# A change to a kernel

A Trainium2 kernel in Tile for eight cores. Each change is traced through the code before it is run; then its result is given, and at the end why.

## The inputs

From the reference program:

~~~python
D_MODEL = 2048
BATCH = 1
SEQ = 256
DEPTH = 2
N_MEM = 256
N_A_LAYERS = DEPTH // 2
N_B_LAYERS = DEPTH - N_A_LAYERS
GLA_HEADS = 4
GLA_DK = D_MODEL // 8
GLA_DV = 3 * D_MODEL // 16
GLA_QK_WIDTH = GLA_HEADS * GLA_DK
GLA_V_WIDTH = GLA_HEADS * GLA_DV
GLA_GATE_RANK = 16
GLA_GATE_TAU = 16.0
GLA_CHUNK = 64
FOX_HEADS = 12
FOX_HEAD_DIM = D_MODEL // 16
FOX_WIDTH = FOX_HEADS * FOX_HEAD_DIM
FOX_BLOCK = 128
MEM_HEADS = 4
MEM_HEAD_DIM = D_MODEL // 16
MEM_WIDTH = MEM_HEADS * MEM_HEAD_DIM
A_MIX_WIDTH = GLA_V_WIDTH + MEM_WIDTH
B_MIX_WIDTH = FOX_WIDTH + MEM_WIDTH
A_IN_WIDTH = 2 * GLA_QK_WIDTH + GLA_V_WIDTH + GLA_GATE_RANK + GLA_V_WIDTH + MEM_WIDTH
B_IN_WIDTH = FOX_WIDTH + MEM_WIDTH
FFN_HIDDEN = 11 * D_MODEL // 4
CONV_WIDTH = 3
EPS = 1e-6
kernel_name = 'hybrid_gla_fox_yoco_block'
_drawn_inputs = setup_float32
def setup_float32(seed: int = 0) -> dict:
    key = jax.random.key(0)
    ks = jax.random.split(key, 24)
    def nrm(k, shape, scale):
        return jax.random.normal(k, shape, jnp.float32) * scale
    out_scale = (2.0 * DEPTH) ** -0.5
    return {
        'x': nrm(ks[0], (BATCH, SEQ, D_MODEL), 1.0),
        'mem': nrm(ks[1], (BATCH, N_MEM, D_MODEL), 1.0),
        'norm_mix': 1.0 + nrm(ks[2], (DEPTH, D_MODEL), 0.02),
        'norm_ffn': 1.0 + nrm(ks[3], (DEPTH, D_MODEL), 0.02),
        'norm_mem': 1.0 + nrm(ks[4], (D_MODEL,), 0.02),
        'norm_final': 1.0 + nrm(ks[5], (D_MODEL,), 0.02),
        'mem_w_kv': nrm(ks[6], (DEPTH, D_MODEL, 2 * MEM_WIDTH), D_MODEL ** -0.5),
        'gla_w_in': nrm(ks[7], (N_A_LAYERS, D_MODEL, A_IN_WIDTH), D_MODEL ** -0.5),
        'gla_w_gate_up': nrm(ks[8], (N_A_LAYERS, GLA_GATE_RANK, GLA_QK_WIDTH), GLA_GATE_RANK ** -0.5),
        'gla_b_gate': 1.0 + nrm(ks[9], (N_A_LAYERS, GLA_QK_WIDTH), 0.5),
        'gla_norm': 1.0 + nrm(ks[10], (N_A_LAYERS, GLA_V_WIDTH), 0.02),
        'gla_w_out': nrm(ks[11], (N_A_LAYERS, A_MIX_WIDTH, D_MODEL), A_MIX_WIDTH ** -0.5 * out_scale),
        'fox_kv_norm': 1.0 + nrm(ks[12], (D_MODEL,), 0.02),
        'fox_w_kv': nrm(ks[13], (D_MODEL, 2 * FOX_WIDTH + FOX_HEADS), D_MODEL ** -0.5),
        'fox_b_f': 3.0 + nrm(ks[14], (FOX_HEADS,), 1.0),
        'fox_w_in': nrm(ks[15], (N_B_LAYERS, D_MODEL, B_IN_WIDTH), D_MODEL ** -0.5),
        'fox_w_out': nrm(ks[16], (N_B_LAYERS, B_MIX_WIDTH, D_MODEL), B_MIX_WIDTH ** -0.5 * out_scale),
        'ffn_w_up': nrm(ks[17], (DEPTH, D_MODEL, 2 * FFN_HIDDEN), D_MODEL ** -0.5),
        'ffn_conv_w': nrm(ks[18], (DEPTH, CONV_WIDTH, 2 * FFN_HIDDEN), CONV_WIDTH ** -0.5),
        'ffn_conv_b': nrm(ks[19], (DEPTH, 2 * FFN_HIDDEN), 0.01),
        'ffn_w_down': nrm(ks[20], (DEPTH, FFN_HIDDEN, D_MODEL), FFN_HIDDEN ** -0.5 * out_scale),
    }
def setup_float32(seed=0):
    import zlib
    import numpy as np
    out = dict(_drawn_inputs(seed))
    spreads = {}
    factors = {'norm_mix': 4.762,
     'norm_ffn': 4.94,
     'norm_mem': 8.0,
     'norm_final': 2.743,
     'gla_norm': 8.0,
     'fox_kv_norm': 8.0,
     'ffn_conv_b': 8.0}
    for name, (base, spread) in spreads.items():
        noise = np.random.default_rng([zlib.crc32(name.encode()), seed]).standard_normal(out[name].shape)
        drawn = base * np.exp(spread * noise) if base else spread * noise
        out[name] = __import__('jax').numpy.asarray(drawn.astype(out[name].dtype))
    for name, factor in factors.items():
        out[name] = (out[name] * factor).astype(out[name].dtype)
    return out
def setup_inputs():
    return {k: jnp.asarray(v).astype(jnp.bfloat16) for k, v in setup_float32(0).items()}
~~~

## The kernel

This version passes the check below. Parts that the changes do not touch are left out, as marked.

~~~python
import contextlib
import functools
import ml_dtypes
import numpy as np
import concourse.bass as bass
from concourse import mybir
BF = mybir.dt.bfloat16
HF = mybir.dt.float16
F32 = mybir.dt.float32
AF = mybir.ActivationFunctionType
OP = mybir.AluOpType
AX = mybir.AxisListType
# ... lines 13 to 58 left out
def kernel(tc, ins, outs):
# ... lines 60 to 65 left out
    V, S, T = nc.vector, nc.scalar, nc.tensor
# ... lines 67 to 71 left out
    with ctx:
        ctx.enter_context(tc.manual_schedule())
        sb = ctx.enter_context(tc.sbuf_pool(name="sb", bufs=1))
# ... lines 75 to 77 left out
        def mm(shape, dt=F32):
            return psm.tile(shape, dt, name="mm", tag="mm")
# ... lines 80 to 83 left out
        pending = []
        def hold(ins):
            pending.append(ins)
        def wload(out, in_, **kw):
            d = nc.sync.dma_start(out=out, in_=in_, **kw)
            while pending:
                tc.add_manual_dep(d.ins, pending.pop().ins.name, SYNC, reason="behind the exchange")
            n = depth[0]
            if len(chain) >= n:
                tc.add_manual_dep(d.ins, chain[-n].ins.name, SYNC, reason="throttle")
            chain.append(d)
            return d
# ... lines 96 to 104 left out
        for hb in range(2):
# ... lines 106 to 113 left out
        S.activation(out=warm[:], in_=warm[:], func=AF.Exp)
# ... lines 115 to 135 left out
        def small_loads2():
            G.dma_start(out=fl[:], in_=flags_d[bass.ds(gpid, 1), :, :].rearrange("o p f -> p (o f)"))
            G.dma_start(out=xsl[:], in_=ins["x"][0, :, bass.ds(gpid * 256, 256)].rearrange("(b p) c -> p b c", p=128))
            for l in range(2):
                for half in range(2):
                    G.dma_start(out=cwr[l * 4:l * 4 + 3, half, :],
                                in_=ins["ffn_conv_w"][l, :, bass.ds(gpid * 704 + half * 5632, 704)])
                    G.dma_start(out=cwr[l * 4 + 3:l * 4 + 4, half, :],
                                in_=ins["ffn_conv_b"][l:l + 1, bass.ds(gpid * 704 + half * 5632, 704)])
        def small_loads3():
            G.dma_start(out=bfox[:], in_=ins["fox_b_f"][bass.ds((gpid % 6) * 2, 2)].rearrange("(o c) -> o c", o=1), cond=gpid < 6)
# ... lines 147 to 149 left out
        def norm_a1(src, nm, tag, fin=True):
            xn = wp.tile([128, 2048], HF, name="xn" + nm, tag=tag)
            ssq = sb.tile([128, 2], F32, name="ssq", tag="ssq", bufs=2)
            S.activation(out=xn[:, 0:1024], in_=src[:, 0:1024], func=AF.Square, accum_out=ssq[:, 0:1])
            V.scalar_tensor_tensor(out=xn[:, 1024:2048], in0=src[:, 1024:2048], scalar=1.0, in1=src[:, 1024:2048],
                                   op0=OP.mult, op1=OP.mult, accum_out=ssq[:, 1:2])
            r = sb.tile([128, 1], F32, name="r" + nm, tag="rstd", bufs=4)
            if fin:
                norm_r(ssq, r)
            return xn, r, ssq
        def norm_r(ssq, r):
            tot = sb.tile([128, 1], F32, name="tot", tag="tot", bufs=2)
            V.scalar_tensor_tensor(out=tot[:], in0=ssq[:, 0:1], scalar=EPS * 2048.0, in1=ssq[:, 1:2], op0=OP.add, op1=OP.add)
            nc.gpsimd.tensor_tensor(out=r[:], in0=tot[:], in1=mhalf[:], op=OP.pow)
        def norm_a2(src, st):
            xn, r, _ = st
            V.tensor_scalar(out=xn[:], in0=src[:], scalar1=r[:], scalar2=2048.0 ** 0.5, op0=OP.mult, op1=OP.mult)
# ... lines 167 to 179 left out
        def warm_pe(n):
            pz = psm.tile([128, 512], F32, name="mm", tag="mm")
# ... lines 182 to 190 left out
        def load_cols(tile, c0, src, width, nsplit, **kw):
            n = 16 // nsplit
            for g in range(nsplit):
                wload(tile[:, g * n:(g + 1) * n, c0:c0 + width],
                      src[g * n * 128:(g + 1) * n * 128, :].rearrange("(k p) c -> p k c", p=128), **kw)
        w_in = ins["gla_w_in"]
        wvo = wp.tile([128, 2, 16, 272], BF, name="wvo", tag="wa")
        load_cols(wvo[:, 0], 0, w_in[0, :, 3584:3600], 16, 1)
        load_cols(wvo[:, 0], 16, w_in[0, :, bass.ds(pid * 192 + 2048, 256)], 256, 2)
        wq0 = wp.tile([128, 16, 256], BF, name="wq0", tag="wb")
        load_cols(wq0, 0, w_in[0, :, bass.ds(head * 256, 256)], 256, 2)
        wk0 = wp.tile([128, 16, 256], BF, name="wk0", tag="wc")
        mt = [sb.tile([128, 2048], BF, name=f"mt{hb}", tag=f"evm{hb}") for hb in range(2)]
        wload(mt[0][:], ins["mem"][0, 0:128, :])
        load_cols(wk0, 0, w_in[0, :, bass.ds(head * 256 + 1024, 256)], 256, 2)
        wload(mt[1][:], ins["mem"][0, 128:256, :])
        wm = wp.tile([128, 16, 320], BF, name="wm", tag="wm")
        wmq, wmkv = wm[:, :, 0:128], wm[:, :, 128:320]
        load_cols(wm, 0, w_in[0, :, bass.ds(head * 128 + 5136, 128)], 128, 2)
        load_cols(wm, 128, ins["mem_w_kv"][0, :, bass.ds(head * 128, 128)], 128, 2)
        load_cols(wm, 256, ins["mem_w_kv"][0, :, bass.ds(pid * 64 + 512, 64)], 64, 1)
        load_cols(wvo[:, 1], 0, w_in[0, :, bass.ds(pid * 192 + 3600, 256)], 256, 2)
        wo0 = wp.tile([128, 8, 2, 256], BF, name="wo0", tag="wd")
        gw = ins["gla_w_out"]
        for g in range(2):
            wload(wo0[:, g * 4:(g + 1) * 4, 0, :],
                  gw[0, g * 768:(g + 1) * 768, :].rearrange("(r q) c -> q r c", q=192)[0:128])
        wload(wo0[0:64, :, 1, :], gw[0, 0:1536, :].rearrange("(r q) c -> q r c", q=192)[128:192])
        wload(wo0[64:128, :, 1, :], gw[0, 1536:2048, :].rearrange("(r q) c -> q r c", q=64))
        CH = [(0, 384), (384, 320)]
        def load_up_jobs(l):
            up, jobs = {}, []
            n = 2 if l else 4
            for ch, (c0, w) in enumerate(CH):
                for part in range(2):
                    t = wp.tile([128, 16, w], BF, name=f"up{l}_{ch}{part}", tag=f"up{ch}{part}")
                    src = ins["ffn_w_up"][l, :, bass.ds(pid * 704 + part * 5632 + c0, w)]
                    for k in range(0, 16, n):
                        jobs.append((t[:, k:k + n, :], src[k * 128:(k + n) * 128, :].rearrange("(k p) c -> p k c", p=128)))
                    up[ch, part] = t
            return up, jobs
        def run_jobs(jobs, n):
            for _ in range(n):
# ... lines 234 to 248 stand in the diff
        V.tensor_copy(out=gM[:], in_=ps[:])
        gT = sb.tile([128, 64], F32, name="gT")
        g_mix0, g_mix1, g_mem, g_kv = gM[:, 0:16], gM[:, 16:32], gT[:, 0:16], gT[:, 16:32]
        g_ffn = [gT[:, 32:34], gT[:, 34:36]]
# ... lines 253 to 258 left out
        isfox, ismem, selp = fl[:, 0:1], fl[:, 1:2], fl[:, 2:10]
        g_kve = sb.tile([128, 16], F32, name="g_kve")
        maskl = sb.tile([128, 2, 256], BF, name="maskl")
        cw = sb.tile([128, 11, 8], F32, name="cw")
        def prep_conv():
# ... lines 264 to 270 left out
            V.tensor_scalar(out=cw[:, 5:10, :], in0=cw[:, 5:10, :], scalar1=0.5, scalar2=None, op0=OP.mult)
            V.tensor_scalar(out=cw[64:128, 10, :], in0=cw[64:128, 10, :], scalar1=0.5, scalar2=None, op0=OP.mult)
        def prep_flags():
            V.tensor_scalar(out=g_kve[:], in0=g_kv, scalar1=isfox, scalar2=ismem, op0=OP.mult, op1=OP.add)
        def prep_mask():
            V.tensor_scalar(out=maskl[:].rearrange("p b k -> p (b k)"), in0=caus, scalar1=isfox, scalar2=None, op0=OP.mult)
        def rstd(ss, n, name):
            r = sb.tile([128, 1], F32, name=name, tag="rstd", bufs=4)
            nc.gpsimd.tensor_scalar(out=r[:], in0=ss, scalar1=EPS * n, scalar2=None, op0=OP.add)
            nc.gpsimd.tensor_tensor(out=r[:], in0=r[:], in1=mhalf[:], op=OP.pow)
            return r
        def norm_b(xn, gain, dst, hb, gs=(0, 1, 2, 3), von=(0, 2)):
            for g in gs:
                ps = mm([128, 4, 128], HF)
# ... lines 285 to 287 left out
                if g in von:
                    V.tensor_tensor(out=dst[:, g * 4:(g + 1) * 4, hb * 128:(hb + 1) * 128], in0=ps[:],
                                    in1=gain[:, g * 4:(g + 1) * 4].unsqueeze(2).to_broadcast([128, 4, 128]), op=OP.mult)
                else:
                    for j in range(4):
# ... lines 293 to 299 stand in the diff
            for m in range(2):
                for b in range(2):
                    T.transpose(ps[:, m, b, :], xsl[:, b, m * 128:(m + 1) * 128], ident)
            V.tensor_copy(out=xs[:], in_=ps[:].rearrange("p m b t -> p m (b t)"))
        class Exchange:
# ... lines 305 to 316 left out
            def send(self, tag, src, **kw):
                ev = self.ev[tag]
                inc = self.cc.remote_dma_broadcast_einops(ev[:], src, remote_sem=self.sem[tag], **kw)
                self.cc.wait_inc(self.sem[tag], inc, acquire=[ev[:]])
                return ev
        def bcast(tag, src):
            return Exchange.cur.send(tag, src, repeat="R p f -> S p R f")
        def a2a(tag, src):
            return Exchange.cur.send(tag, src, rearrange="R p S f -> S p R f")
        ctx.callback(lambda: Exchange.cur.cm.__exit__(None, None, None))
        MX = [("m0", 256, HF), ("x0", 129, F32), ("m1", 256, HF), ("x1", 129, F32)]
        def softmax_a(ps):
# ... lines 329 to 332 left out
            S.activation(out=p[:], in_=ps, func=AF.Exp, bias=nmx[:], accum_out=sume[:])
            return p, sume
        def softmax_p(ps):
            return softmax_b(softmax_a(ps))
        def softmax_b(st):
            p, sume = st
            rs = sb.tile([128, 1], F32, name="rs", tag="rs", bufs=4)
            V.reciprocal(out=rs[:], in_=sume[:])
            V.tensor_scalar(out=p[:], in0=p[:], scalar1=rs[:], scalar2=None, op0=OP.mult)
            return p
        def softmax_t(p):
            pp = sm([128, 2, 128], HF)
            for b in range(2):
                T.transpose(pp[:, b, :], p[:, b * 128:(b + 1) * 128], identh[:])
# ... lines 347 to 353 stand in the diff
        gate = sb.tile([128, 2, 256], HF, name="gate", tag="g0")
        qg = sb.tile([128, 2, 256], HF, name="qg", tag="g1")
        kg = sb.tile([128, 2, 256], HF, name="kg", tag="g2")
        vg = sb.tile([128, 2, 192], HF, name="vg")
# ... lines 358 to 360 left out
        qE = [sb.tile([128, 2, 8, 128], HF, name=f"qE{h}", tag=f"Y{h}", bufs=1) for h in range(2)]
        scr = [wp.tile([128, 5120], HF, name=f"scr{h}", tag=f"up1{h}") for h in range(2)]
# ... lines 363 to 365 left out
        msgs = [sb.tile([128, 2, 128], HF, name=f"msg{h}", tag=f"msg{h}", bufs=1) for h in range(2)]
        def ts(hb):
            return slice(hb * 128, hb * 128 + 128)
        glr = sb.tile([128, 2, 16], HF, name="glr")
        def gla_vg(hb):
            p = mm([128, 208])
            for kt in range(16):
                T.matmul(p[:], lhsT=h0[:, kt, ts(hb)], rhs=wvo[:, 0, kt, 0:208], start=kt == 0, stop=kt == 15)
            V.tensor_copy(out=glr[:, hb, :], in_=p[:, 0:16])
            S.activation(out=vg[:, hb, :], in_=p[:, 16:208], func=AF.Copy)
        def gla_gate(fill):
            pg = sm([16, 256], HF)
            for hb in range(2):
                T.transpose(pg[:, ts(hb)], glr[:, hb, :], identh[:])
            glT = sb.tile([16, 256], HF, name="glT")
            V.tensor_copy(out=glT[:], in_=pg[:])
            gp = mm([128, 2, 256])
            for hb in range(2):
                T.matmul(gp[:, hb, :], lhsT=glT[:, ts(hb)], rhs=wgu[:], start=True, stop=False)
# ... lines 385 to 387 left out
            S.activation(out=ab[:], in_=gp[:], func=AF.Abs)
            S.activation(out=ab[:], in_=ab[:], func=AF.Exp, scale=-1.0)
            S.activation(out=ab[:], in_=ab[:], func=AF.Ln, bias=1.0)
            V.scalar_tensor_tensor(out=gate[:], in0=gp[:], scalar=0.0, in1=ab[:], op0=OP.min, op1=OP.subtract)
        def gla_qk(w, dst, scale, ms=(0, 1), act=(0,)):
            for m in ms:
                p = mm([128, 256])
                for kt in range(16):
                    T.matmul(p[:], lhsT=w[:, kt, m * 128:(m + 1) * 128], rhs=h0[:, kt, 0:256], start=kt == 0, stop=kt == 15)
                if m in act:
                    S.activation(out=dst[:, m, :], in_=p[:], func=AF.Copy, scale=scale)
                else:
                    V.tensor_scalar(out=dst[:, m, :], in0=p[:], scalar1=scale, scalar2=None, op0=OP.mult)
        def gla_exp(hb):
            E = Es[hb]
            for d in range(2):
                gd = gate[:, hb, d * 128:(d + 1) * 128]
                for half in range(2):
                    pe = mm([128, 512])
# ... lines 407 to 412 left out
                    S.activation(out=E[:, d, half * 4:half * 4 + 4, :], in_=pe[:].rearrange("p (l t) -> p l t", l=4), func=AF.Exp)
            return E
        def gla_qE(hb, E):
            nq = 8 if hb == 1 else 7
            for d in range(2):
                V.tensor_tensor(out=qE[hb][:, d, 0:nq, :], in0=E[:, d, 0:nq, :],
                                in1=qg[:, d:d + 1, ts(hb)].to_broadcast([128, nq, 128]), op=OP.mult)
        def gla_kE(hb, E):
            nk = 8 if hb == 0 else 7
            for d in range(2):
                V.tensor_tensor(out=kE[hb][:, d, 0:nk, :], in0=E[:, d, 0:nk, :],
                                in1=kg[:, d:d + 1, ts(hb)].to_broadcast([128, nk, 128]), op=OP.mult)
        def gla_att(hb):
            pas = []
            for half in range(2):
                pa = sm([128, 4, 128])
                for j in range(4):
                    L = half * 4 + j
                    for d in range(2):
                        if L < 7:
                            T.matmul(pa[:, j, :], lhsT=kE[hb][:, d, L, :], rhs=qE[hb][:, d, L, :], start=d == 0, stop=d == 1)
                        else:
                            T.matmul(pa[:, j, :], lhsT=kg[:, d, ts(hb)], rhs=qg[:, d, ts(hb)], start=d == 0, stop=d == 1)
                pas.append(pa)
            return pas
        def gla_mask(hb, pas):
            attm = attms[hb]
            for half in range(2):
                V.tensor_tensor(out=attm[:, half * 4:half * 4 + 4, :], in0=pas[half][:], in1=maskt[:, half * 4:half * 4 + 4, :], op=OP.mult)
            return attm
        kdT = sb.tile([128, 2, 128], HF, name="kdT")
        def gla_state_t():
            kd = mm([128, 2, 128], HF)
            for d in range(2):
                T.transpose(kd[:, d, :], kE[0][:, d, 7, :], identh[:])
            S.activation(out=kdT[:], in_=kd[:], func=AF.Copy)
        def gla_state():
            pst = mm([128, 2, 192])
            for d in range(2):
                T.matmul(pst[:, d, :], lhsT=kdT[:, d, :], rhs=vg[:, 0, :], start=True, stop=True)
            S.activation(out=state[:], in_=pst[:], func=AF.Copy)
        def gla_o(hb, attm):
            po = mm([128, 192])
            for L in range(8):
                T.matmul(po[:], lhsT=attm[:, L, :], rhs=vg[:, hb, :], start=L == 0, stop=(L == 7 and hb == 0))
            if hb == 1:
                for d in range(2):
                    T.matmul(po[:], lhsT=qE[1][:, d, 7, :], rhs=state[:, d, :], start=False, stop=d == 1)
            junk = sb.tile([128, 192], HF, name="ojunk", tag="ojunk", bufs=2)
            S.activation(out=junk[:], in_=po[:], func=AF.Square, accum_out=oss[:, hb:hb + 1])
            V.tensor_copy(out=osb[:, hb, :], in_=po[:])
        def gla_norm(ev):
            tmp8 = sb.tile([128, 2, 8], F32, name="tmp8")
            tot = sb.tile([128, 2], F32, name="otot")
            V.tensor_tensor(out=tmp8[:], in0=ev[:].rearrange("p r h -> p h r"), in1=selp.unsqueeze(1).to_broadcast([128, 2, 8]), op=OP.mult)
            V.tensor_reduce(out=tot[:], in_=tmp8[:], axis=AX.X, op=OP.add)
            r = sb.tile([128, 2], F32, name="ro")
            V.tensor_scalar(out=tot[:], in0=tot[:], scalar1=EPS * 384.0, scalar2=None, op0=OP.add)
            nc.gpsimd.tensor_tensor(out=r[:], in0=tot[:], in1=mhalf[:].to_broadcast([128, 2]), op=OP.pow)
            for hb in range(2):
                V.tensor_scalar(out=osb[:, hb, :], in0=osb[:, hb, :], scalar1=r[:, hb:hb + 1], scalar2=0.5 * 384.0 ** 0.5,
                                op0=OP.mult, op1=OP.mult)
        def gla_og(hb):
            p = mm([128, 192])
            for kt in range(16):
                T.matmul(p[:], lhsT=h0[:, kt, ts(hb)], rhs=wvo[:, 1, kt, 0:192], start=kt == 0, stop=kt == 15)
            th = sb.tile([128, 192], HF, name="th", tag="th", bufs=2)
            S.activation(out=th[:], in_=p[:], func=AF.Tanh, scale=0.5)
            V.scalar_tensor_tensor(out=sg[:, hb, :], in0=th[:], scalar=1.0, in1=p[:], op0=OP.add, op1=OP.mult)
        def gla_msg(hb):
            msg = msgs[hb]
            og = sb.tile([128, 192], HF, name="og", tag="og", bufs=2)
            V.tensor_tensor(out=og[:], in0=osb[:, hb, :], in1=sg[:, hb, :], op=OP.mult)
# ... lines 486 to 488 left out
            V.tensor_scalar(out=msg[:, 0, :], in0=pt[:, 0, :], scalar1=g_gn[:, 0:1], scalar2=None, op0=OP.mult)
            hold(V.tensor_scalar(out=msg[0:64, 1, :], in0=pt[0:64, 1, :], scalar1=g_gn[0:64, 1:2], scalar2=None, op0=OP.mult))
            return bcast(f"m{hb}", msg[:].rearrange("p m t -> p (m t)"))
        mqT = sb.tile([128, 256], HF, name="mqT")
        def mem_k():
            pk = mm([128, 256])
            for kt in range(16):
                T.matmul(pk[:], lhsT=wmkv[:, kt, 0:128], rhs=memT[:, kt, :], start=kt == 0, stop=kt == 15)
            S.activation(out=mkT[:], in_=pk[:], func=AF.Copy)
        def mem_v():
            for b in range(2):
                pv = mm([128, 64])
                for kt in range(16):
                    T.matmul(pv[:], lhsT=memT[:, kt, b * 128:(b + 1) * 128], rhs=wmkv[:, kt, 128:192], start=kt == 0, stop=kt == 15)
                S.activation(out=mv[:, b, :], in_=pv[:], func=AF.Copy)
        def mem_q():
            pq = mm([128, 256])
            for kt in range(16):
                T.matmul(pq[:], lhsT=wmq[:, kt, :], rhs=h0[:, kt, 0:256], start=kt == 0, stop=kt == 15)
            S.activation(out=mqT[:], in_=pq[:], func=AF.Copy, scale=128.0 ** -0.5)
        def mem_scores(hb):
            sc = mm([128, 256])
            T.matmul(sc[:], lhsT=mqT[:, ts(hb)], rhs=mkT[:], start=True, stop=True)
            return softmax_a(sc[:])
        def mem_pv(hb, ps):
            pT = softmax_t(ps[hb])
            po = sm([128, 128])
            for b in range(2):
                T.matmul(po[64:128, :], lhsT=mv[:, b, :], rhs=pT[:, b, :], start=b == 0, stop=b == 1)
            V.tensor_copy(out=msgs[hb][64:128, 1, :], in_=po[64:128, :])
        def fx1(hb, add, gain):
            cur = xs[:, :, ts(hb)]
            V.tensor_add(out=cur, in0=add, in1=cur)
            msgf = sb.tile([128, 129], F32, name="xmsg", tag=f"xmsg{hb}", bufs=1)
            msg = msgf[:].bitcast(HF)
            sq = sb.tile([128, 2, 128], BF, name="sq", tag="sq", bufs=2)
            S.activation(out=sq[:], in_=cur, func=AF.Square)
            if gain is None:
                V.tensor_copy(out=msg[:, 0:256].rearrange("p (m t) -> p m t", m=2), in_=cur)
            else:
# ... lines 529 to 542 stand in the diff
            V.tensor_reduce(out=tot[:], in_=ev[:, :, 128:129].rearrange("p r o -> p (r o)"), axis=AX.X, op=OP.add)
            r = sb.tile([128, 1], F32, name="rx", tag="rx", bufs=2)
            nc.gpsimd.tensor_tensor(out=r[:], in0=tot[:], in1=mhalf[:], op=OP.pow)
            return r
        def rc2(r):
            pr = sm([128, 128])
            T.matmul(pr[:], lhsT=r[:].to_broadcast([128, 128]), rhs=identf[:], start=True, stop=True)
            Rt = sb.tile([128, 1, 128], HF, name="R", tag="R", bufs=2)
            S.activation(out=Rt[:, 0, :], in_=pr[:], func=AF.Copy, scale=2048.0 ** 0.5)
            return Rt
        def scale_in(ev, Rt, dst, c0):
            for g in range(2):
                V.tensor_tensor(out=dst[:, g * 8:(g + 1) * 8, c0:c0 + 128].rearrange("p (r m) t -> p r m t", m=2),
                                in0=ev[:, g * 4:(g + 1) * 4, :].bitcast(HF)[:, :, 0:256].rearrange("p r (m t) -> p r m t", m=2),
                                in1=Rt[:].unsqueeze(1).to_broadcast([128, 4, 2, 128]), op=OP.mult)
        def out_proj(ev, wo):
            p = mm([128, 2, 128])
            for m in range(2):
                for r in range(8):
                    for kt in range(2):
                        T.matmul(p[:, m, :], lhsT=wo[:, r, kt, m * 128:(m + 1) * 128], rhs=ev[:, r, kt * 128:(kt + 1) * 128],
                                 start=(r == 0 and kt == 0), stop=(r == 7 and kt == 1))
            return p[:]
        upt = [None, None]
        hids = [sb.tile([128, 6, 128], HF, name=f"hid{h}") for h in range(2)]
        for h in range(2):
            V.memset(hids[h][64:128, 5, :], 0.0)
        def make_upt(l, up):
            t = sb.tile([128, 16, 128], BF, name="upt", tag="upt")
            for part in range(2):
                V.tensor_copy(out=t[:, :, part * 64:part * 64 + 64], in_=up[1, part][:, :, 256:320])
            upt[l] = t
        def ffn_up(hb, l, up, hF, hooks={}):
            hid = hids[hb]
            ya_ = [None]
            def finish(i, j, part, m, p):
                c = lambda tap: cw[:, m, l * 4 + tap:l * 4 + tap + 1]
                a = sb.tile([128, 128], HF, name="ca", tag="ca", bufs=3)
                S.activation(out=a[:], in_=p[:, 2:130], func=AF.Identity, scale=c(2), bias=c(3))
                b = sb.tile([128, 128], HF, name="cc", tag="cc", bufs=3)
                S.activation(out=b[:], in_=p[:, 1:129], func=AF.Copy, scale=c(1))
                y = sb.tile([128, 128], HF, name="cb", tag="cb", bufs=4)
                V.scalar_tensor_tensor(out=y[:], in0=p[:, 0:128], scalar=c(0), in1=a[:], op0=OP.mult, op1=OP.add)
# ... lines 586 to 598 left out
                if part == 1 or j == 5:
                    th = sb.tile([128, 128], HF, name="fth", tag="fth", bufs=2)
                    S.activation(out=th[0:n, :], in_=ya[0:n, :], func=AF.Tanh, scale=0.5)
                    V.scalar_tensor_tensor(out=th[0:n, :], in0=th[0:n, :], scalar=1.0, in1=ya[0:n, :], op0=OP.add, op1=OP.mult)
                    V.tensor_tensor(out=hid[0:n, j, :], in0=th[0:n, :], in1=yv_[0:n, :], op=OP.mult)
            post = None
            for i in range(11):
                j, part = (i // 2, i % 2) if i < 6 else (5, 0) if i == 6 else ((i - 1) // 2, (i - 1) % 2)
                m = j + 5 * part if j < 5 else 10
                p = mm([128, 130])
                for kt in range(16):
# ... lines 610 to 615 left out
                    T.matmul(p[:], lhsT=lw, rhs=hF[:, kt, hb * 128:hb * 128 + 130], start=kt == 0, stop=kt == 15)
                if post is not None:
                    post()
                post = functools.partial(finish, i, j, part, m, p)
                for f in hooks.get(i, ()):
                    f()
            post()
# ... lines 623 to 628 stand in the diff
                    o = g * 4 + q
                    for kt in ks:
                        T.matmul(pp[g][:, q, :], lhsT=dn[kt][:, o * 128:(o + 1) * 128], rhs=hid[:, kt, :], start=(kt == 0 and q == 0), stop=(kt == 4 and q == 3))
            def evac(g):
                src = pp[g][:].rearrange("p (s m) t -> p s (m t)", s=2)
                if g < 3:
                    if g == 1:
                        V.tensor_copy(out=Y[:, g * 2:g * 2 + 2, :], in_=src)
# ... lines 637 to 644 stand in the diff
            part(1, [0, 1, 2, 5])
            part(0, [3, 4])
            evac(0)
            part(1, [3, 4])
            evac(1)
# ... lines 650 to 655 stand in the diff
            V.tensor_add(out=t1[:], in0=ev[:, 0:4, :], in1=ev[:, 4:8, :])
            t2 = sb.tile([128, 2, 256], F32, name="t2", tag="t2", bufs=1)
            V.tensor_add(out=t2[:], in0=t1[:, 0:2, :], in1=t1[:, 2:4, :])
            t3 = sb.tile([128, 256], F32, name="t3", tag="t3", bufs=2)
# ... lines 660 to 666 stand in the diff
        norm_b(xa[0], g_mix0, h0, 0, von=(0, 2, 3))
        norm_b(xb[0], g_mix0, h0, 1, von=(0, 2))
        gla_vg(0)
        gla_vg(1)
# ... lines 671 to 680 left out
        norm_b(ma[0], g_mem, memT, 0, (0, 1), (0, 1))
        mb = norm_a1(mt[1], "m1", "up01", False)
# ... lines 683 to 696 left out
        norm_b(ma[0], g_mem, memT, 0, (2, 3), ())
# ... lines 698 to 701 left out
        norm_b(mb[0], g_mem, memT, 1, (0, 1), (1,))
        gla_o(0, at0)
        gla_o(1, at1)
        up0, jobs0 = load_up_jobs(0)
        run_jobs(jobs0, 10)
        evt = bcast("t", oss[:])
        norm_b(mb[0], g_mem, memT, 1, (2, 3), (3,))
# ... lines 709 to 713 left out
        sc = [softmax_b(sc[0]), softmax_b(sc[1])]
# ... lines 715 to 717 left out
        run_jobs(jobs0, 1)
        mem_pv(1, sc)
        ev1 = gla_msg(1)
        run_jobs(jobs0, 3)
        small_loads3()
        dn5.append(wp.tile([128, 2048], BF, name="dn5", tag="dn5"))
        nc.gpsimd.memset(dn5[0][64:128, :], 0.0)
# ... lines 725 to 735 stand in the diff
        wfl = wp.tile([128, 16, 2], BF, name="wfl", tag="wfl")
        wo1 = wp.tile([128, 8, 2, 256], BF, name="wo1", tag="wd")
        fkv = ins["fox_w_kv"]
        mkv = ins["mem_w_kv"]
        V.memset(wfl[:], 0.0)
        load_cols(wq1, 0, ins["fox_w_in"][0, :, :], 256, 4)
        for j, t in enumerate((wfk, wfv)):
# ... lines 743 to 751 stand in the diff
                                        in1=g[:, k0:k0 + 4].unsqueeze(2).to_broadcast([128, 4, 256]), op=OP.mult)
            return f
        def fold(t, g, kts, eng):
            def f():
                for kt in kts:
                    if eng == "v":
                        V.tensor_scalar(out=t[:, kt, :], in0=t[:, kt, :], scalar1=g[:, kt:kt + 1], scalar2=None, op0=OP.mult)
                    else:
                        S.activation(out=t[:, kt, :], in_=t[:, kt, :], func=AF.Copy, scale=g[:, kt:kt + 1])
            return f
        class Box:
            pass
        def rhooks(src, dst, c0):
            b = Box()
            def a():
                b.r = rc1(src())
            def c():
                b.R = rc2(b.r)
            def d():
                scale_in(src(), b.R, dst, c0)
            return [a, c, d]
        def rcv(ev, dst, c0):
            for f in rhooks(lambda: ev, dst, c0):
# ... lines 775 to 781 stand in the diff
            def c():
# ... lines 783 to 821 stand in the diff
        HL = []
        def l1_q(hb):
            for m in range(2):
                p = mm([128, 128])
# ... lines 826 to 840 stand in the diff
            for kt in range(16):
                T.matmul(pf[:], lhsT=h1[:, kt, ts(hb)], rhs=wfl[:, kt, :], start=kt == 0, stop=False)
            T.matmul(pf[:], lhsT=ones_row[:], rhs=bfox[:], start=False, stop=True)
            lf = sb.tile([128, 2], F32, name="lf", tag="lf", bufs=2)
            ll = sb.tile([128, 2], F32, name="ll", tag="ll", bufs=2)
            S.activation(out=lf[:], in_=pf[:], func=AF.Abs)
            V.tensor_scalar(out=ll[:], in0=pf[:], scalar1=0.0, scalar2=None, op0=OP.min)
            S.activation(out=lf[:], in_=lf[:], func=AF.Exp, scale=-1.0)
            S.activation(out=lf[:], in_=lf[:], func=AF.Ln, bias=1.0)
            LF[hb] = (lf, ll)
        def l1_fb(hb):
            lf, ll = LF[hb]
            V.tensor_sub(out=ll[:], in0=lf[:], in1=ll[:])
            V.tensor_scalar(out=ll[:], in0=ll[:], scalar1=isfox, scalar2=None, op0=OP.mult)
            hl = sb.tile([128, 2, 2, 128], HF, name="hl", tag="hl", bufs=2)
            lo = sb.tile([128, 2], F32, name="lo", tag="lo", bufs=2)
            V.tensor_copy(out=hl[:, 0, :, :], in_=ll[:].unsqueeze(2).to_broadcast([128, 2, 128]))
# ... lines 858 to 871 stand in the diff
            for sbk in range(hb + 1):
                for part in range(2):
                    T.matmul(sc[:], lhsT=HL[sbk][:, part, j, :], rhs=ut[:, sbk, :], start=False, stop=False)
            T.matmul(sc[:], lhsT=ident, rhs=maskl[:, hb, :], start=False, stop=True)
            return softmax_a(sc[:])
        def l1_pv(hb, j, p, msg):
            pT = softmax_t(p)
# ... lines 879 to 936 stand in the diff
            y = ysum(yv[hb])
            cur = xs[:, :, ts(hb)]
            V.tensor_add(out=cur, in0=y, in1=cur)
            sq = sb.tile([128, 2, 128], BF, name="sq", tag="sq", bufs=2)
            xg = sb.tile([128, 2, 128], HF, name="xg", tag="xg", bufs=2)
            S.activation(out=sq[:], in_=cur, func=AF.Square)
            for m in range(2):
                V.tensor_scalar(out=xg[:, m, :], in0=xs[:, m, ts(hb)], scalar1=g_fin[:, m:m + 1], scalar2=None, op0=OP.mult)
            oq[hb] = (sq, xg)
        def out2(hb):
            sq, xg = oq[hb]
            msgf = sb.tile([128, 129], F32, name="xmsg", tag=f"xmsg{hb}", bufs=1)
            msg = msgf[:].bitcast(HF)
# ... lines 950 to 955 left out
            V.tensor_copy(out=msg[:, 0:256], in_=pt[:].rearrange("p m t -> p (m t)"))
            V.tensor_scalar(out=msgf[:, 128:129], in0=pq[:], scalar1=EPS * 256.0, scalar2=None, op0=OP.add)
            fin_ev[hb] = bcast(f"x{hb}", msgf[:])
        def out3(hb):
            ev = fin_ev[hb]
            r = rc1(ev)
            ot = sb.tile([128, 8, 256], BF, name="ot", tag=f"Y{hb}", bufs=1)
            V.tensor_scalar(out=ot[:], in0=ev[:].bitcast(HF)[:, :, 0:256], scalar1=r[:], scalar2=2048.0 ** 0.5, op0=OP.mult, op1=OP.mult)
            nc.sync.dma_start(out=outs[0][0, ts(hb), :], in_=ot[:].rearrange("p r f -> p (r f)"))
        hid[1] = ffn_up(1, 1, up1, hF1, {4: [lambda: out1(0)], 8: [lambda: out2(0)]})
        yv[1] = ffn_down(1, dn1, hid[1], {1: [lambda: out3(0)]})
# ... lines 967 to 969 left out
~~~

## The check

Each version is built for the chip and then run in the instruction-level simulator with its race detector on. The run must end, and the outputs must be finite and agree with the reference within bounds. A version can fail by a data race, a semaphore race, a deadlock, NaN or inf, wrong values, a read of memory that it has not written, or a refusal by the build. The simulator fills memory that was never written with NaN and refuses most reads of bytes that still belong to an earlier tile. Tile gives a tile its slot at its first write; tiles of one tag take their slots in the order in which the code first writes them, while other ready work may be reordered; a deadlock over slots is found when the kernel is built.

## Change 1, to the kernel above

~~~diff
--- before.py
+++ after.py
@@ -234,15 +234,15 @@
                 wload(*jobs.pop(0))
         dn5 = []
         def load_dn(l):
-            dn = []
+            dn, jobs = [], []
             big = wp.tile([128, 4, 2048], BF, name=f"dnb{l}", tag="wa")
             for kt in range(6):
                 n = 128 if kt < 5 else 64
                 t = big[:, kt, :] if kt < 4 else dn5[0] if kt == 5 else wp.tile([128, 2048], BF, name=f"dn{l}_{kt}", tag=f"dn{kt}")
                 for hc in range(2):
-                    wload(t[0:n, hc * 1024:(hc + 1) * 1024], ins["ffn_w_down"][l, kt * 128:kt * 128 + n, hc * 1024:(hc + 1) * 1024])
+                    jobs.append((t[0:n, hc * 1024:(hc + 1) * 1024], ins["ffn_w_down"][l, kt * 128:kt * 128 + n, hc * 1024:(hc + 1) * 1024]))
                 dn.append(t)
-            return dn
+            return dn, jobs
         gM = sb.tile([128, 32], F32, name="gM")
         ps = sm([128, 32], BF)
         T.transpose(ps[:], rows[:], ident[0:32, 0:32])
@@ -293,7 +293,7 @@
                         kt = g * 4 + j
                         S.activation(out=dst[:, kt, hb * 128:(hb + 1) * 128], in_=ps[:, j, :], func=AF.Copy,
                                      scale=gain[:, kt:kt + 1])
-        h0 = sb.tile([128, 16, 258], HF, name="h0", tag="h", bufs=2)
+        h0 = sb.tile([128, 16, 258], HF, name="h0", tag="h", bufs=1)
         xs = sb.tile([128, 2, 256], F32, name="xs")
         def prep_xs():
             ps = sm([128, 2, 2, 128], BF)
@@ -347,7 +347,10 @@
             pT = sb.tile([128, 2, 128], HF, name="pT", tag="pT", bufs=2)
             V.tensor_copy(out=pT[:], in_=pp[:])
             return pT
-        memT = sb.tile([128, 16, 256], HF, name="memT")
+        hm = sb.tile([128, 2, 16, 256], HF, name="hm")
+        h1, memT = hm[:, 0], hm[:, 1]
+        V.memset(h1[:, :, 128:256], 0.0)
+        sel = nc.tensor.partition_id() // 6
         state = sb.tile([128, 2, 192], HF, name="state")
         mkT = sb.tile([128, 256], HF, name="mkT")
         mv = sb.tile([128, 2, 64], HF, name="mv")
@@ -529,14 +532,13 @@
                 for m in range(2):
                     V.tensor_scalar(out=msg[:, m * 128:(m + 1) * 128], in0=xs[:, m, ts(hb)], scalar1=gain[:, m:m + 1], scalar2=None, op0=OP.mult)
             return msgf, sq
-        def fx2(hb, st, held=False):
+        def fx2(hb, st):
             msgf, sq = st
             pq = sm([128, 1])
             for m in range(2):
                 T.matmul(pq[:], lhsT=sq[:, m, :], rhs=ones_col[:], start=m == 0, stop=m == 1)
             last = V.tensor_scalar(out=msgf[:, 128:129], in0=pq[:], scalar1=EPS * 256.0, scalar2=None, op0=OP.add)
-            if held:
-                hold(last)
+            hold(last)
             return bcast(f"x{hb}", msgf[:])
         def rc1(ev):
             tot = sb.tile([128, 1], F32, name="xtot", tag="xtot", bufs=2)
@@ -623,6 +625,7 @@
             return hid
         def ffn_down(hb, dn, hid, hooks={}):
             Y = sb.tile([128, 8, 256], HF, name="Y", tag=f"Y{hb}", bufs=1)
+            hold_y = []
             pp = [mm([128, 4, 128]) for g in range(4)]
             def part(g, ks):
                 for q in range(4):
@@ -637,8 +640,8 @@
                     else:
                         S.activation(out=Y[:, g * 2:g * 2 + 2, :], in_=src, func=AF.Copy)
                 else:
-                    S.activation(out=Y[:, 6, :], in_=src[:, 0, :], func=AF.Copy)
-                    V.tensor_copy(out=Y[:, 7, :], in_=src[:, 1, :])
+                    hold_y.append(S.activation(out=Y[:, 6, :], in_=src[:, 0, :], func=AF.Copy))
+                    hold_y.append(V.tensor_copy(out=Y[:, 7, :], in_=src[:, 1, :]))
                 for f in hooks.get(g, ()):
                     f()
             part(0, [0, 1, 2, 5])
@@ -650,6 +653,7 @@
             for g in (2, 3):
                 part(g, [0, 1, 2, 5, 3, 4])
                 evac(g)
+            pending.extend(hold_y)
             return a2a(f"m{hb}", Y[:])
         def ysum(ev):
             t1 = sb.tile([128, 4, 256], HF, name="t1", tag="t1", bufs=1)
@@ -660,7 +664,7 @@
             V.tensor_add(out=t3[:], in0=t2[:, 0, :], in1=t2[:, 1, :])
             return t3[:].rearrange("p (m t) -> p m t", m=2)
         def new_hF(l):
-            hF = sb.tile([128, 16, 258], HF, name=f"hF{l}", tag="h", bufs=2)
+            hF = sb.tile([128, 16, 258], HF, name=f"hF{l}", tag="h", bufs=1)
             V.memset(hF[:, :, 0:2], 0.0)
             return hF
         small_loads()
@@ -725,11 +729,12 @@
         prep_xs()
         prep_conv()
         f0 = fx1(0, out_proj(ev0, wo0), g_ffn[0])
-        evx = [fx2(0, f0, True), None]
+        evx = [fx2(0, f0), None]
         run_jobs(jobs0, 2)
         f1 = fx1(1, out_proj(ev1, wo0), g_ffn[0])
         depth[0] = 3
-        dn0 = load_dn(0)
+        dn0, jobsd = load_dn(0)
+        run_jobs(jobsd, 12)
         wq1 = wp.tile([128, 16, 256], BF, name="wq1", tag="wm")
         wfk = wp.tile([128, 16, 256], BF, name="wfk", tag="wb")
         wfv = wp.tile([128, 16, 256], BF, name="wfv", tag="wc")
@@ -743,9 +748,10 @@
             load_cols(t, 0, fkv[:, bass.ds((pid % 6) * 256 + j * 1536, 256)], 256, 2, cond=pid < 6)
             load_cols(t, 0, mkv[1, :, bass.ds((pid % 2) * 256 + j * 512, 256)], 256, 2, cond=pid >= 6)
         wload(wfl[:], fkv[:, bass.ds((pid % 6) * 2 + 3072, 2)].rearrange("(k p) c -> p k c", p=128), cond=pid < 6)
+        jobs1 = []
         for g in range(4):
-            wload(wo1[:, g * 2:(g + 1) * 2, :, :],
-                  ins["fox_w_out"][0, g * 512:(g + 1) * 512, :].rearrange("(r m p) c -> p r m c", m=2, p=128))
+            jobs1.append((wo1[:, g * 2:(g + 1) * 2, :, :],
+                          ins["fox_w_out"][0, g * 512:(g + 1) * 512, :].rearrange("(r m p) c -> p r m c", m=2, p=128)))
         def pfold(t, g, k0):
             def f():
                 nc.gpsimd.tensor_tensor(out=t[:, k0:k0 + 4, :], in0=t[:, k0:k0 + 4, :],
@@ -775,7 +781,7 @@
                 f()
         xn = [None, None]
         yv = [None, None]
-        def fhooks(hb, gain):
+        def fhooks(hb, gain, after):
             b = Box()
             def a():
                 b.y = ysum(yv[hb])
@@ -783,39 +789,39 @@
                 b.st = fx1(hb, b.y, gain)
             def d():
                 xn[hb] = fx2(hb, b.st)
+                after()
             return [a, c, d]
         hF = new_hF(0)
         rcv(evx[0], hF, 2)
         evx[1] = fx2(1, f1)
+        pending.clear()
         rh = rhooks(lambda: evx[1], hF, 130)
-        def memsel():
-            V.tensor_scalar(out=memT[:].rearrange("p k t -> p (k t)"), in0=memT[:].rearrange("p k t -> p (k t)"),
-                            scalar1=ismem, scalar2=None, op0=OP.mult)
-        hid = [ffn_up(0, 0, up0, hF, {1: [lambda: make_upt(0, up0)], 4: [rh[0]], 6: [rh[1]], 7: [rh[2]], 10: [memsel]}), None]
+        hid = [ffn_up(0, 0, up0, hF, {1: [lambda: make_upt(0, up0)], 4: [rh[0]], 6: [rh[1]], 7: [rh[2]]}), None]
         Exchange("s1", MX)
         for w, g, n in ((wq1, g_mix1, 16), (wfk, g_kve, 8)):
             for k0 in range(0, n, 4):
                 pfold(w, g, k0)()
         hooks = {g: [fold(wfv, g_kve, [4 * g, 4 * g + 1], "s"), fold(wfv, g_kve, [4 * g + 2, 4 * g + 3], "v")] for g in range(4)}
         yv[0] = ffn_down(0, dn0, hid[0], hooks)
+        run_jobs(jobs1, 4)
         for k0 in (8, 12):
             pfold(wfk, g_kve, k0)()
-        h1 = sb.tile([128, 16, 258], HF, name="h1", tag="h", bufs=2)
-        hk = memT
-        def mkhk(q):
-            def f():
-                k = slice(q * 4, q * 4 + 4)
-                V.scalar_tensor_tensor(out=hk[:, k, ts(0)], in0=h1[:, k, ts(0)], scalar=isfox, in1=memT[:, k, ts(0)], op0=OP.mult, op1=OP.add)
-            return f
-        fh = fhooks(0, None)
+        up1 = [None]
+        def load_up1():
+            u, j = load_up_jobs(1)
+            up1[0] = u
+            jobs1.extend(j)
+            run_jobs(jobs1, 12)
+        fh = fhooks(0, None, load_up1)
         rh = rhooks(lambda: xn[0], h1, 0)
-        hooks = {4: [fh[0]], 5: [fh[1]], 8: [fh[2]]}
+        def late_prep():
+            prep_mask()
+            V.tensor_tensor(out=wfl[:], in0=wfl[:], in1=g_kve[:].unsqueeze(2).to_broadcast([128, 16, 2]), op=OP.mult)
+        hooks = {4: [fh[0]], 6: [fh[1]], 7: [fh[2]], 9: [late_prep]}
         hid[1] = ffn_up(1, 0, up0, hF, hooks)
-        hooks = {2: [rh[0]], 3: [rh[1], rh[2], mkhk(0), mkhk(1), mkhk(2), mkhk(3)]}
+        hooks = {2: [rh[0]], 3: [rh[1], rh[2]]}
         yv[1] = ffn_down(1, dn0, hid[1], hooks)
-        up1, jobs1 = load_up_jobs(1)
-        run_jobs(jobs1, 32)
-        dn1 = load_dn(1)
+        run_jobs(jobs1, 11)
         qT = sb.tile([128, 2, 256], HF, name="qT", tag="g0")
         kT = sb.tile([128, 2, 256], HF, name="kT", tag="g1")
         vv = sb.tile([128, 2, 256], HF, name="vv", tag="g2")
@@ -826,15 +832,15 @@
                 for kt in range(16):
                     T.matmul(p[:], lhsT=wq1[:, kt, m * 128:(m + 1) * 128], rhs=h1[:, kt, ts(hb)], start=kt == 0, stop=kt == 15)
                 S.activation(out=qT[:, m, ts(hb)], in_=p[:], func=AF.Copy, scale=128.0 ** -0.5)
-        def l1_k(hb, src, fin):
+        def kvcols(kt, cols):
+            return hm[:, bass.ds(sel, 1), kt, cols].rearrange("p o t -> p (o t)")
+        def l1_k(cols):
             for m in range(2):
-                p = mm([128, 128])
+                p = mm([128, 256])
+                n = cols.stop - cols.start
                 for kt in range(16):
-                    T.matmul(p[:], lhsT=wfk[:, kt, m * 128:(m + 1) * 128], rhs=src[:, kt, ts(hb)], start=kt == 0, stop=kt == 15)
-                if fin:
-                    V.scalar_tensor_tensor(out=kT[:, m, ts(hb)], in0=p[:], scalar=isfox, in1=kT[:, m, ts(hb)], op0=OP.mult, op1=OP.add)
-                else:
-                    S.activation(out=kT[:, m, ts(hb)], in_=p[:], func=AF.Copy)
+                    T.matmul(p[:, 0:n], lhsT=wfk[:, kt, m * 128:(m + 1) * 128], rhs=kvcols(kt, cols), start=kt == 0, stop=kt == 15)
+                S.activation(out=kT[:, m, cols], in_=p[:, 0:n], func=AF.Copy)
         LF = [None, None]
         def l1_fa(hb):
             pf = sm([128, 2])
@@ -858,14 +864,11 @@
             V.tensor_sub(out=lo[:], in0=ll[:], in1=hl[:, 0, :, 0])
             V.tensor_copy(out=hl[:, 1, :, :], in_=lo[:].unsqueeze(2).to_broadcast([128, 2, 128]))
             HL.append(hl)
-        def l1_v(hb, src, fin):
+        def l1_v(hb):
             p = mm([128, 256])
             for kt in range(16):
-                T.matmul(p[:], lhsT=src[:, kt, ts(hb)], rhs=wfv[:, kt, :], start=kt == 0, stop=kt == 15)
-            if fin:
-                V.scalar_tensor_tensor(out=vv[:, hb, :], in0=p[:], scalar=isfox, in1=vv[:, hb, :], op0=OP.mult, op1=OP.add)
-            else:
-                S.activation(out=vv[:, hb, :], in_=p[:], func=AF.Copy)
+                T.matmul(p[:], lhsT=kvcols(kt, ts(hb)), rhs=wfv[:, kt, :], start=kt == 0, stop=kt == 15)
+            S.activation(out=vv[:, hb, :], in_=p[:], func=AF.Copy)
         def l1_sc(hb, j):
             sc = mm([128, 256])
             T.matmul(sc[:], lhsT=qT[:, j, ts(hb)], rhs=kT[:, j, :], start=True, stop=False)
@@ -879,58 +882,62 @@
             po = sm([128, 128])
             for b in range(2):
                 T.matmul(po[:], lhsT=vv[:, b, j * 128:(j + 1) * 128], rhs=pT[:, b, :], start=b == 0, stop=b == 1)
-            V.tensor_copy(out=msg[:, j, :], in_=po[:])
+            hold(V.tensor_copy(out=msg[:, j, :], in_=po[:]))
         hF1 = new_hF(1)
         HF1 = [hF1]
         msg1 = [sb.tile([128, 2, 128], HF, name="msg", tag=f"msg{hb}", bufs=1) for hb in range(2)]
-        prep_mask()
-        V.tensor_tensor(out=wfl[:], in0=wfl[:], in1=g_kve[:].unsqueeze(2).to_broadcast([128, 16, 2]), op=OP.mult)
-        fh = fhooks(1, None)
+        up1 = up1[0]
+        fh = fhooks(1, None, lambda: run_jobs(jobs1, 9))
         rh = rhooks(lambda: xn[1], h1, 128)
         l1_fa(0)
         l1_q(0)
         l1_fb(0)
-        l1_k(0, hk, False)
+        l1_k(slice(0, 256))
         fh[0]()
-        l1_v(0, hk, False)
+        pA = [l1_sc(0, 0), l1_sc(0, 1)]
         fh[1]()
-        l1_k(1, memT, False)
+        pA = [softmax_b(pA[0]), softmax_b(pA[1])]
+        l1_v(0)
         fh[2]()
+        l1_v(1)
         Exchange("s0", MX, {"x1": "Y1"})
-        pA = [l1_sc(0, 0), l1_sc(0, 1)]
-        pA = [softmax_b(pA[0]), softmax_b(pA[1])]
-        l1_v(1, memT, False)
         l1_pv(0, 0, pA[0], msg1[0])
         l1_pv(0, 1, pA[1], msg1[0])
         evm = [bcast("m0", msg1[0][:].rearrange("p m t -> p (m t)")), None]
-        make_upt(1, up1)
+        dn1, jobsd = load_dn(1)
+        run_jobs(jobsd, 5)
+        rh[0]()
+        po0 = out_proj(evm[0], wo1)
+        rh[1]()
+        rh[2]()
+        f0 = fx1(0, po0, g_ffn[1])
+        l1_fa(1)
+        evx[0] = fx2(0, f0)
+        run_jobs(jobsd, 7)
+        l1_q(1)
+        l1_k(ts(1))
+        l1_fb(1)
+        pB = [l1_sc(1, 0), l1_sc(1, 1)]
+        l1_v(1)
+        pB = [softmax_b(pB[0]), softmax_b(pB[1])]
+        l1_pv(1, 0, pB[0], msg1[1])
+        l1_pv(1, 1, pB[1], msg1[1])
+        evm[1] = bcast("m1", msg1[1][:].rearrange("p m t -> p (m t)"))
+        rh = rhooks(lambda: evx[0], HF1[0], 2)
         rh[0]()
         rh[1]()
         rh[2]()
-        l1_fa(1)
-        l1_q(1)
-        l1_k(1, h1, True)
-        l1_fb(1)
-        pB = [l1_sc(1, 0), l1_sc(1, 1)]
-        l1_v(1, h1, True)
-        pB = [softmax_b(pB[0]), softmax_b(pB[1])]
-        f0 = fx1(0, out_proj(evm[0], wo1), g_ffn[1])
-        l1_pv(1, 0, pB[0], msg1[1])
-        l1_pv(1, 1, pB[1], msg1[1])
-        evm[1] = bcast("m1", msg1[1][:].rearrange("p m t -> p (m t)"))
-        evx[0] = fx2(0, f0)
-        rh = rhooks(lambda: evx[0], HF1[0], 2)
-        po1 = out_proj(evm[1], wo1)
-        rh[0]()
-        rh[1]()
-        rh[2]()
-        f1 = fx1(1, po1, g_ffn[1])
+        st1 = Box()
+        def proj1():
+            st1.po = out_proj(evm[1], wo1)
+        def upd1():
+            st1.f = fx1(1, st1.po, g_ffn[1])
         def send_x1():
-            evx[1] = fx2(1, f1)
+            evx[1] = fx2(1, st1.f)
         rh = rhooks(lambda: evx[1], hF1, 130)
-        hid[0] = ffn_up(0, 1, up1, hF1, {1: [send_x1], 6: [rh[0]], 8: [rh[1]], 9: [rh[2]]})
+        hid[0] = ffn_up(0, 1, up1, hF1, {1: [lambda: make_upt(1, up1)], 4: [proj1], 5: [upd1], 6: [send_x1]})
         Exchange("s1", MX)
-        yv[0] = ffn_down(0, dn1, hid[0])
+        yv[0] = ffn_down(0, dn1, hid[0], {0: [rh[0]], 2: [rh[1], rh[2]]})
         fin_ev = [None, None]
         oq = [None, None]
         def out1(hb):
~~~

### Trace

1. The hunks, in order.
 - `load_dn` returns (tiles, jobs) instead of issuing loads. Tags wa, dn4, and `dn5[0]`.
 - Tag "h" goes from 2 buffers to 1, for `h0` and both `hF`.
 - `memT` becomes `hm[:, 1]`, and `h1` becomes `hm[:, 0]` with columns 128:256 zeroed. `sel` is PE's core id // 6.
 - `fx2` always holds. `ffn_down` holds its last two evacuations, and `l1_pv` holds its copy.
 - `wo1` loads become `jobs1`.
 - `fhooks` gains `after`. `memsel` and `mkhk` go.
 - `up1` loads move into a hook of `ffn_up(1, 0, ...)`.
 - `l1_k` and `l1_v` read `kvcols`, with no second summing pass.
 - The layer-1 sequence is reordered, with `evx[1]` consumed inside `ffn_down(0, dn1, ...)`.

2. Space. Before: 2 × 16·258·2 = 16512 B of "h" plus 8192 B of `memT`, 24704 B. After: 8256 + 2·16·256·2 = 16384, 24640 B. That is 64 B smaller.

3. Job counts. `load_dn` makes 6 × 2 = 12 jobs. `run_jobs(jobsd, 12)` drains layer 0; layer 1 runs 5 + 7 = 12, the 7 before `ffn_up(0, 1, ...)`. `jobs1` holds 4 wo1 jobs, drained by `run_jobs(jobs1, 4)`. Then 4 tiles × 8 = 32 are added, drained as 12 + 11 + 9 = 32. The 9 run in `fh[2]` of hb=1, ahead of `make_upt(1, up1)`. `jobs1` is bound before each call, and `up1 = up1[0]` runs after the hook set it. Every weight byte has a writer before its reader.

4. Does the hook at i=7 load into up0 tiles that are still needed? Twelve jobs cover all of tile (0,0) and four jobs of (0,1), tags up00 and up01. In `ffn_up`, i = 0..5 gives j = 0..2, which is columns 0:384, chunk 0. i=6 is j=5, and from i=7 on j is 3 or 4, chunk 1. So hb=1's chunk-0 reads are already in the code at i=7, and the readers that the load waits for are earlier matmuls. Chunk-1 tiles get their first load in `run_jobs(jobs1, 11)`: jobs 12–15 finish (0,1), 16–22 start (1,0), after `ffn_up(1, 0, ...)` ended. No cycle.

5. Can the one-slot "h" tag deadlock? `h0` is read by the GLA and memory projections; the shown calls precede `hF = new_hF(0)`. `hF0` is last read in `ffn_up(1, 0, ...)`, and `new_hF(1)` stands after `ffn_down(1, dn0, ...)`. Neither successor is written before its predecessor's last reader in code order, so each wait can be met.

6. The holds. `wload` pops `pending` and takes `.ins.name`; the held values are returns of V and S calls, the same kind as the old `hold(V.tensor_scalar(...))`. Every held instruction precedes the load that waits for it, on its own core. `pending.clear()` only drops an ordering nicety, since `bcast` itself reads `msgf` as a tracked source. Entries left after the final wload are harmless.

7. Is `h1` written before each read? `V.memset(h1[:, :, 128:256], 0.0)` fills the second half. `rh[2]` through `scale_in(..., h1, 0)` fills columns 0:128 in `ffn_down(1, dn0, ...)`. `l1_k(slice(0, 256))` on cores 0–5 (sel 0) thus reads real columns and zeros. On cores 6 and 7, 7 // 6 = 1 selects `memT`, written by `norm_b(..., memT, 0/1, ...)`. `bass.ds(sel, 1)` stays within 2. The dynamic index is an element step inside the partition, and partitions still come from dim 0, as the Trainium skill's SBUF page demands.

8. Are the values equal? Formerly fox keys were h1·isfox + memT·ismem for hb=0, zero in the second half, with h1 added later. On a fox core `hm[:, 0]` gives that directly; on a memory core `memT` was multiplied by 1 and h1 by 0. `l1_k(ts(1))` recomputes kT columns 128:256 and `l1_v(1)` recomputes `vv[:, 1]` after `rh[2]` fills `h1` 128:256. A memory core recomputes the same numbers. On a fox core hb=0 queries see zero V in the second block, as before. The shape holds: `p[:, 0:n]` has n=256, then n=128, and 256 fp32 fit a bank.

9. Does the recomputation overwrite something still in use? `l1_sc(0, j)` reads kT, and `l1_pv(0, j)` reads `vv[:, 1]`; both stand ahead of the second `l1_k` and `l1_v(1)`, so these are tracked WAR edges.

10. `late_prep` multiplies `wfl` by `g_kve` at hook 9; `wload(wfl...)` is earlier and `l1_fa(0)` later. It runs once, and `prep_mask` likewise runs before `l1_sc`.

11. PSUM. `proj1` at i=4 keeps an mm tile until `upd1` at i=5: p4, the projection and p5 are live, three, while `ffn_down` holds four mm tiles at once. `po0` is held across `rc2`, which uses `sm`. `ffn_down`'s hooks use only `sm`. The pool's buffer count is left out, but four are demonstrably available.

12. Exchange order. s0 now sends m0, x0, m1, x1; destinations and semaphores go by tag (`self.ev[tag]`, `self.sem[tag]`). Could a faster core overwrite a peer's buffer? x0 reuses the place of `xn[0]`. A sender's x0 needs every core's s0 m0, sent after that core's `scale_in` of `xn[0]` fed `h1`. m1 follows `yv[1]`, which each core summed before sending `xn[1]`, and the sender needs `xn[1]` from all. s0's x1 lies in "Y1"; its sender has every core's m1. All close by data dependence.

13. `Exchange("s1", MX)` now opens while `evx[1]` is unread; `rh[0]` reads it after `evac(0)`. Its wait was traced in `send` at hook 6, and the bytes are in tag Y1, whose next writer is `ffn_down(1, dn1, ...)`, after `rh[2]`. s1's m0, sent to `evm0`, needs the sender past `proj1`, hence all cores' m1, which each issued after `po0` read `evm[0]`. Lines 305–316, the exchange's entry and exit, are left out; in the old code too `xn[1]` was read after the following `Exchange("s0", ...)`.

14. `hF1` columns. `ffn_up(0, 1, ...)` reads 0:130: zeros 0:2 and `evx[0]` in 2:130. Columns 130:258 are written in `ffn_down(0, ...)`, before `ffn_up(1, 1, ...)` reads 128:258. `make_upt(1, up1)` at i=1 precedes i=6, the j=5 step. `proj1` at 4, `upd1` at 5 and `send_x1` at 6 are in the right order, each core having sent m1 before waiting for it.

15. Weighing. No fault was found in the printed lines. The riskiest new access is the register-indexed matmul operand `hm[:, bass.ds(sel, 1), kt, cols]` against later writes of `h1` 128:256; it closes with the memset and with `rh[2]` standing before `l1_k(ts(1))`. What remains open is the hidden Exchange code and the acceptance of the PE-side dynamic operand. The forecast is a pass.

Verdict before the run: it passes the check (chance of passing: 84 in 100).

### Result

The version passed the check.

## Why change 1 passed

A near version read memory that it had not written, or went out of bounds:

~~~text
concourse.bass_interp.WorkerFailure: Worker process crashed during simulation: 4 (exit code 1), 5 (exit code 1), 6 (exit code 1)
Worker 4 raised RuntimeError: Attempt to read data for sbuf tensor kT_1902 (id: 226) accessed memory that's potentially conflicting with
- qg_222 (line 357, id: 52)
(The other workers' errors are in this exception's `raised`, and on stderr.)
~~~

From that version to this one:

~~~diff
--- before.py
+++ after.py
@@ -350,4 +350,5 @@
         hm = sb.tile([128, 2, 16, 256], HF, name="hm")
         h1, memT = hm[:, 0], hm[:, 1]
+        V.memset(h1[:, :, 128:256], 0.0)
         sel = nc.tensor.partition_id() // 6
         state = sb.tile([128, 2, 192], HF, name="state")
@@ -832,12 +833,13 @@
                     T.matmul(p[:], lhsT=wq1[:, kt, m * 128:(m + 1) * 128], rhs=h1[:, kt, ts(hb)], start=kt == 0, stop=kt == 15)
                 S.activation(out=qT[:, m, ts(hb)], in_=p[:], func=AF.Copy, scale=128.0 ** -0.5)
-        def kvcols(kt, hb):
-            return hm[:, bass.ds(sel, 1), kt, ts(hb)].rearrange("p o t -> p (o t)")
-        def l1_k(hb):
+        def kvcols(kt, cols):
+            return hm[:, bass.ds(sel, 1), kt, cols].rearrange("p o t -> p (o t)")
+        def l1_k(cols):
             for m in range(2):
-                p = mm([128, 128])
+                p = mm([128, 256])
+                n = cols.stop - cols.start
                 for kt in range(16):
-                    T.matmul(p[:], lhsT=wfk[:, kt, m * 128:(m + 1) * 128], rhs=kvcols(kt, hb), start=kt == 0, stop=kt == 15)
-                S.activation(out=kT[:, m, ts(hb)], in_=p[:], func=AF.Copy)
+                    T.matmul(p[:, 0:n], lhsT=wfk[:, kt, m * 128:(m + 1) * 128], rhs=kvcols(kt, cols), start=kt == 0, stop=kt == 15)
+                S.activation(out=kT[:, m, cols], in_=p[:, 0:n], func=AF.Copy)
         LF = [None, None]
         def l1_fa(hb):
@@ -866,5 +868,5 @@
             p = mm([128, 256])
             for kt in range(16):
-                T.matmul(p[:], lhsT=kvcols(kt, hb), rhs=wfv[:, kt, :], start=kt == 0, stop=kt == 15)
+                T.matmul(p[:], lhsT=kvcols(kt, ts(hb)), rhs=wfv[:, kt, :], start=kt == 0, stop=kt == 15)
             S.activation(out=vv[:, hb, :], in_=p[:], func=AF.Copy)
         def l1_sc(hb, j):
@@ -891,5 +893,5 @@
         l1_q(0)
         l1_fb(0)
-        l1_k(0)
+        l1_k(slice(0, 256))
         fh[0]()
         pA = [l1_sc(0, 0), l1_sc(0, 1)]
@@ -898,4 +900,5 @@
         l1_v(0)
         fh[2]()
+        l1_v(1)
         Exchange("s0", MX, {"x1": "Y1"})
         l1_pv(0, 0, pA[0], msg1[0])
@@ -913,5 +916,5 @@
         run_jobs(jobsd, 7)
         l1_q(1)
-        l1_k(1)
+        l1_k(ts(1))
         l1_fb(1)
         pB = [l1_sc(1, 0), l1_sc(1, 1)]
~~~

`l1_sc(0, j)` takes `rhs=kT[:, j, :]`, all 256 key columns, even for the first 128 queries, and `l1_pv` reads `vv[:, b, ...]` for b = 0 and 1. So both halves of `kT` and `vv` must be written before `l1_sc(0, 0)` and `l1_pv(0, 0, ...)`.

This version does so. `l1_k(slice(0, 256))` copies `p[:, 0:n]` with n = 256 into `kT[:, m, cols]`, and `l1_v(1)` stands before the first `l1_pv`. The source holds data: on cores 0 to 5 `sel` is 0 and columns 128:256 of `h1` come from `V.memset(h1[:, :, 128:256], 0.0)`; on 6 and 7 they are `memT`.

The near version called `l1_k(0)`, filling only columns 0:128. `kT` shares tag "g1" with `qg`, so the other 128 columns still belonged to that tile. The message names exactly `kT` and `qg`. It lists workers 4, 5 and 6 as crashed, and prints the error of worker 4 alone. Its `vv[:, 1]` would have been unwritten at the first `l1_pv` too (not run that far).

The rule that a read may not meet an earlier tile's bytes comes from the check and the message. The pass settles nothing about the chip.

The trace in hindsight. The forecast was right. One step was false, though the verdict did not turn on it: step 11 says that `ffn_down` holds four mm tiles at once. A tile takes its slot at its first write; `pp[2]` is first written after `evac(0)` and `evac(1)`, and `pp[3]` after `evac(2)`, so the printed order needs only two of them at once. Steps 7 and 8 decided it: `l1_k(slice(0, 256))` over real columns plus zeros. They traced the source `hm`, but no step asked outright whether `kT` and `vv[:, 1]`, the tiles in reused tags, were full before the first `l1_sc` and `l1_pv`; step 9 saw those reads only as reads ahead of the second write. That was the near version's fault.

Steps 12 and 13 rested on the left-out `Exchange` lines for which place each message occupies, step 5 on left-out calls for `h0`, and the four mm buffers of step 11 are not shown by the printed lines. The result settles the open doubt of step 15: the build takes the `bass.ds(sel, 1)` matmul operand, and the simulator finds no race.

To carry over. When a projection is split by column block and its output tile reuses a tag, compare the columns written before the first consumer with the columns that consumer reads, masked or zero blocks included.
